# A change to a kernel

A Trainium2 kernel in raw Bass. Each change is traced through the code before it is run; then its result is given, and at the end why.

## The inputs

From the reference program:

~~~python
D_MODEL = 1024
BATCH = 1
SEQ = 512
DEPTH = 1
DEC_BATCH = 1
DEC_SEQ = 512
PAST_LEN = 128
MEM_LEN = 256
MLA_HEADS = 8
QK_NOPE_DIM = 64
QK_ROPE_DIM = 32
V_HEAD_DIM = 64
Q_LORA_RANK = 384
KV_LORA_RANK = 256
MLA_WIDTH = MLA_HEADS * V_HEAD_DIM
FNET_GROUPS = 4
FNET_GROUP_DIM = 128
FNET_WIDTH = FNET_GROUPS * FNET_GROUP_DIM
MIX_WIDTH = MLA_WIDTH + FNET_WIDTH
IN_WIDTH = Q_LORA_RANK + KV_LORA_RANK + QK_ROPE_DIM + FNET_WIDTH
XATTN_HEADS = 4
XATTN_HEAD_DIM = D_MODEL // XATTN_HEADS
D_FF = -(-8 * D_MODEL // (3 * 256)) * 256
ROPE_BASE = 10000.0
Q_BLOCK = 128
NORM_EPS = 1e-6
kernel_name = "hymba_mla_fnet_memory_encoder"
_drawn_inputs = setup_inputs
def setup_inputs(seed: int = 0) -> dict:
    key = jax.random.key(seed)
    ks = jax.random.split(key, 24)
    f32 = jnp.float32
    def w(k, shape, fan_in):
        return jax.random.normal(k, shape, f32) * (fan_in ** -0.5)
    def gain(k, shape):
        return 1.0 + 0.01 * jax.random.normal(k, shape, f32)
    L = DEPTH
    return {
        "x_prompt": jax.random.normal(ks[0], (BATCH, SEQ, D_MODEL), f32),
        "x_sample": jax.random.normal(ks[1], (DEC_BATCH, DEC_SEQ, D_MODEL), f32),
        "mem_prompt": jax.random.normal(ks[2], (BATCH, MEM_LEN, D_MODEL), f32),
        "mem_sample": jax.random.normal(ks[3], (DEC_BATCH, MEM_LEN, D_MODEL), f32),
        "ln_mix_g": gain(ks[4], (L, D_MODEL)),
        "w_in": w(ks[5], (L, D_MODEL, IN_WIDTH), D_MODEL),
        "q_norm_g": gain(ks[6], (L, Q_LORA_RANK)),
        "w_uq": w(ks[7], (L, Q_LORA_RANK, MLA_HEADS * (QK_NOPE_DIM + QK_ROPE_DIM)), Q_LORA_RANK),
        "kv_norm_g": gain(ks[8], (L, KV_LORA_RANK)),
        "w_ukv": w(ks[9], (L, KV_LORA_RANK, MLA_HEADS * (QK_NOPE_DIM + V_HEAD_DIM)), KV_LORA_RANK),
        "w_fnet": w(ks[10], (L, FNET_GROUPS, FNET_GROUP_DIM, FNET_GROUP_DIM), FNET_GROUP_DIM),
        "w_out": w(ks[11], (L, MIX_WIDTH, D_MODEL), MIX_WIDTH),
        "ln_x_g": gain(ks[12], (L, D_MODEL)),
        "mem_norm_g": gain(ks[13], (L, D_MODEL)),
        "w_xq": w(ks[14], (L, D_MODEL, D_MODEL), D_MODEL),
        "w_xkv": w(ks[15], (L, D_MODEL, 2 * D_MODEL), D_MODEL),
        "w_xo": w(ks[16], (L, D_MODEL, D_MODEL), D_MODEL),
        "ln_ffn_g": gain(ks[17], (L, D_MODEL)),
        "w_gate_up": w(ks[18], (L, D_MODEL, 2 * D_FF), D_MODEL),
        "w_down": w(ks[19], (L, D_FF, D_MODEL), D_FF),
        "final_norm_g": gain(ks[20], (D_MODEL,)),
    }
def setup_inputs(seed=0):
    import zlib
    import numpy as np
    out = dict(_drawn_inputs(seed))
    spreads = {}
    factors = {'ln_mix_g': 8.0,
     'q_norm_g': 8.0,
     'kv_norm_g': 8.0,
     'ln_x_g': 8.0,
     'mem_norm_g': 8.0,
     'ln_ffn_g': 8.0,
     'final_norm_g': 5.908}
    for name, (base, spread) in spreads.items():
        noise = np.random.default_rng([zlib.crc32(name.encode()), seed]).standard_normal(out[name].shape)
        drawn = base * np.exp(spread * noise) if base else spread * noise
        out[name] = __import__('jax').numpy.asarray(drawn.astype(out[name].dtype))
    for name, factor in factors.items():
        out[name] = (out[name] * factor).astype(out[name].dtype)
    return out
~~~

## The kernel

This version passes the check below. Parts that the changes do not touch are left out, as marked.

~~~python
from contextlib import ExitStack
import numpy as np
import concourse.bass as bass
from concourse import mybir
F32 = mybir.dt.float32
F32R = mybir.dt.float32r
ALU = mybir.AluOpType
ACT = mybir.ActivationFunctionType
AX = mybir.AxisListType
ds = bass.ds
P = 128
BANK = 512
BANKS = 8
RING = 6
EPS = 1e-6
class Count:
    def __init__(self, sem, per, bias=0):
        self.sem, self.per, self.bias = sem, per, bias
    def at(self, g, n):
        return self.bias + g * self.per + n
def constant_tables(seq, rope_dim, rope_base, gdim):
# ... lines 22 to 31 left out
    norm = 1.0 / np.sqrt(seq * gdim)
    dft = np.stack([np.cos(theta) * norm, -np.sin(theta) * norm], axis=1).reshape(P, -1).astype(f)
    c = np.arange(gdim)
# ... lines 35 to 41 stand in the diff
    QR, KR = w_uq.shape[0], w_ukv.shape[0]
    FG, FD = w_fnet.shape[0], w_fnet.shape[1]
    FW = FG * FD
    ROPE = w_in.shape[1] - QR - KR - FW
    HALF = ROPE // 2
    HEADS = 8
    DQ = w_uq.shape[1] // HEADS
# ... lines 49 to 51 left out
    XH = 4
    XD = D // XH
    FF = w_down.shape[0]
    T = S // P
    MT = M // P
    KD = D // P
    ZW = QR + KR + ROPE
    ZP = ZW // 2
    CQ, CK = QR // P, KR // P
# ... lines 61 to 65 left out
    assert (T, FG, DV, ROOT, KD) == (4, 4, 64, T, 8) and DKV == P and FD == P and CHUNKS % 2 == 1
    OUT_ROWS = [(k + PAIRS) % KD for k in range(KD)]
# ... lines 68 to 74 stand in the diff
             ("q0", T, (w_uq, CQ, 0, QP)),
             ("kv0", T, (w_ukv, CK, 0, BANK)), ("kv1", T, (w_ukv, CK, BANK, BANK)),
             ("q1", T, (w_uq, CQ, QP, QP)),
# ... lines 78 to 84 left out
    for name, count, product in order:
        TEN[name] = tenancies
# ... lines 87 to 95 left out
    NW = len(tiles)
# ... lines 97 to 117 left out
    with ctx:
        nc_base = (nc.sbuf_base + 63) // 64 * 64
        K = 1024
        def at(name, kb, shape, dt=F32):
            return nc.alloc_sbuf_tensor_at(name, shape, dt, offset=nc_base + int(kb * K))
        def sem(name):
            return ctx.enter_context(nc.semaphore(name))
        x_res = at("x_res", 0, [P, G * T, D])
        w_hi = at("w_hi", 32, [P, RING, BANK], F32R)
        w_lo = at("w_lo", 44, [P, RING, BANK], F32R)
        w_raw = at("w_raw", 56, [P, RING, BANK])
        ident = at("ident", 68, [P, P])
        rope = at("rope", 68.5, [P, 2, T, HALF])
        stats = at("stats", 69, [P, 128])
        dft_hi = at("dft_hi", 70, [P, 2, 4, P], F32R)
        dft_lo = at("dft_lo", 74, [P, 2, 4, P], F32R)
        cw_hi = at("cw_hi", 78, [P, FG, 2, P], F32R)
        cw_lo = at("cw_lo", 82, [P, FG, 2, P], F32R)
        act_hi = at("act_hi", 86, [P, KD, S], F32R)
        act_lo = at("act_lo", 102, [P, KD, S], F32R)
        R = 118
        dft_raw = at("dft_raw", R + 77, [P, 2, 4, P])
        chan_raw = at("chan_raw", R + 81, [P, 2, P])
        fnet_raw = at("fnet_raw", R + 82, [P, FG, P])
# ... lines 142 to 147 stand in the diff
        v_hi = at("v_hi", R + 16, [P, FG, S], F32R)
        v_lo = at("v_lo", R + 24, [P, FG, S], F32R)
        f_hi = at("f_hi", R + 32, [P, FG, 4, 2, P], F32R)
# ... lines 151 to 187 left out
        xpt_hi = at("xpt_hi", R + 72, [P, 2, MT, S], F32R)
        xpt_lo = at("xpt_lo", R + 80, [P, 2, MT, S], F32R)
# ... lines 190 to 208 left out
        y_gain = at("y_gain", 174, [P, D])
        ps = ctx.enter_context(nc.psum_tensor("ps", [P, BANKS, BANK], F32))
        mean_sq = stats[:, 0:8]
# ... lines 212 to 217 stand in the diff
        rowinv = stats[:, 56:64]
        half_sq = stats[:, 64:68]
        raw_full = [Count(sem(f"raw_full{s}"), NW // RING * 16) for s in range(RING)]
        w_hi_done = Count(sem("w_hi_done"), NW)
        w_ready = Count(sem("w_ready"), NW, RING)
        w_used = Count(sem("w_used"), NW - len(pass_end))
        psum_full = Count(sem("psum_full"), tenancies, 8)
        psum_free = Count(sem("psum_free"), tenancies, 1)
        const_in = sem("const_in")
        chan_in = sem("chan_in")
        const_mid = sem("const_mid")
        cw_full = sem("cw_full")
        cw_hi_done = sem("cw_hi_done")
        const_ready = sem("const_ready")
        dft_ready = sem("dft_ready")
        x_in = [sem(f"x_in{t}") for t in range(T)]
        x1_in = sem("x1_in")
        ident_in = sem("ident_in")
        gain_n_in = sem("gain_n_in")
        cgain_in = sem("cgain_in")
        mem_in = sem("mem_in")
        xgain_in = sem("xgain_in")
        ffn_gain_in = sem("ffn_gain_in")
# ... lines 241 to 247 stand in the diff
        v_ready = Count(sem("v_ready"), FG)
        u_even = Count(sem("u_even"), FG)
        o1_copied = Count(sem("o1_copied"), FG)
        fodd_hi = Count(sem("fodd_hi"), FG)
        f_ready = Count(sem("f_ready"), FG)
# ... lines 253 to 322 left out
        x22_gained = sem("x22_gained")
        half_eps = sem("half_eps")
# ... lines 325 to 340 stand in the diff
            n += count
        hi_done.per = n
        scale = float(DQ) ** -0.5
        xscale = float(XD) ** -0.5
        def wait_tile_used(eng, g, w):
            if w in pass_end:
                eng.wait_ge(psum_full.sem, psum_full.at(g, pass_end[w]))
            else:
                eng.wait_ge(w_used.sem, w_used.at(g, w + 1 - sum(e < w for e in pass_end)))
        NORM3 = 0
# ... lines 351 to 392 left out
        XS_BANK = [(TEN["xo0"] + i) % BANKS for i in range(4)]
        XT_BANK = [(TEN["xo0"] + i) % BANKS for i in (4, 5)]
        XO_BANK = [(TEN["xo0"] + i) % BANKS for i in (6, 7)]
        QK_BANK = (0, 7)
        S_BANK = (5, 6, 1, 2)
        TV_BANK = 3
        assert S_BANK[1] == S_BANK[0] + 1 and S_BANK[3] == S_BANK[2] + 1
# ... lines 400 to 428 stand in the diff
                    sp.dma_start(m_tok[:, t, :], mem[g, t * P:(t + 1) * P, :]).then_inc(mem_in, 16)
                sp.dma_start(m_gain[:], mem_norm_g.partition_broadcast(P)).then_inc(mem_in, 16)
                sp.dma_start(x_gain[:], ln_x_g.partition_broadcast(P)).then_inc(xgain_in, 16)
# ... lines 432 to 438 stand in the diff
            def first_tile(v):
                q, p = VISITS[v]
# ... lines 441 to 530 left out
        def _(pool):
            pool.sem_inc(w_ready.sem, w_ready.bias)
            pool.sem_inc(y_ready.sem, y_ready.bias)
            def sub(out, whole, hi):
                return nc.gpsimd.tensor_tensor(out, whole, hi.bitcast(F32), ALU.subtract)
            def weight_lo(g, w):
# ... lines 537 to 539 left out
                sub(w_lo[:, s, 0:n], w_raw[:, s, 0:n], w_hi[:, s, 0:n]).then_inc(w_ready.sem, 1)
            def weights_lo(g, name, start=0, stop=None):
                nk = next(p[1] for m, _, p in order if m == name)
# ... lines 543 to 550 stand in the diff
                pool.wait_ge(fodd_hi.sem, fodd_hi.at(g, c + 1))
                sub(f_lo[:, c, 2:4].rearrange("p k r c -> p (k r) c"), f_odd[:, c % 2],
                    f_hi[:, c, 2:4].rearrange("p k r c -> p (k r) c")).then_inc(f_ready.sem, 1)
            def rotate_key(g):
                pool.wait_ge(psum_free.sem, psum_free.at(g, TEN["z1"] + T))
# ... lines 556 to 575 left out
            def head_out(g, h, pair, j, staging):
# ... lines 577 to 582 left out
                sub(act_lo[o, pair, :], y_sum[o, :], act_hi[o, pair, :]).then_inc(y_ready.sem, 1)
                pool.wait_ge(y_ready.sem, y_ready.at(g, h + 1))
            for g in range(G):
# ... lines 586 to 591 stand in the diff
                    weights_lo(g, f"z{i}", 6, 8)
# ... lines 593 to 595 left out
                pool.wait_ge(psum_free.sem, psum_free.at(g, TEN["kv0"] + T))
# ... lines 597 to 677 left out
        def _(act):
            def copy(out, in_):
                return nc.scalar.activation(out, in_, ACT.Copy)
# ... lines 681 to 683 left out
            def weight_hi(g, w):
                n = tiles[w % NW].shape[1]
                s = w % RING
                act.wait_ge(raw_full[s].sem, raw_full[s].at(g, (w // RING + 1) * 16))
                copy(w_hi[:, s, 0:n], w_raw[:, s, 0:n]).then_inc(w_hi_done.sem, 1)
            def weights_hi(g, name, start=0, stop=None):
                nk = next(p[1] for m, _, p in order if m == name)
                for w in range(W[name] + start, W[name] + (nk if stop is None else stop)):
                    wait_tile_used(act, g, w)
                    weight_hi(g, w + RING)
            def square(g, n, src, junk, col, width):
                if n is not None:
                    act.wait_ge(squares.sem, squares.at(g, n))
                return nc.scalar.activation(junk, src, ACT.Square, scale=float(width) ** -0.5,
                                            accum_out=mean_sq[:, col:col + 1]).then_inc(squares.sem, 1)
            def root(g, n, start, cols):
                act.wait_ge(squares.sem, squares.at(g, n))
                nc.scalar.activation(std[:, start:start + cols], mean_sq[:, start:start + cols], ACT.Sqrt,
                                     bias=eps[:, 0:1]).then_inc(stds.sem, 1)
            def hi_out(g, ten, out, in_):
                act.wait_ge(psum_full.sem, psum_full.at(g, ten + 1))
                copy(out, in_).then_inc(hi_done.sem, 1)
            def bank(ten, n=BANK):
                return ps[:, ten % BANKS, 0:n]
# ... lines 708 to 743 left out
            def head_slot(g, h, slot, pair, first=False, scores=True, qk=True):
# ... lines 745 to 756 left out
                if scores:
# ... lines 758 to 780 stand in the diff
                    weights_hi(g, "z0", c, c + 1)
                def fourier_in(c):
                    ten = FA[c]
                    hi_out(g, ten, f_hi[:, c, 0:2].rearrange("p k r c -> p (k r c)"), bank(ten))
                    act.wait_ge(psum_free.sem, psum_free.at(g, ten + 2))
# ... lines 786 to 852 left out
                def x_exp(h):
                    act.wait_ge(xnegated.sem, xnegated.at(g, h + 1))
                    for t in range(T):
                        c = (h % 2) * T + t
                        nc.scalar.activation(xprob[:, h % 2, t, :],
                                             ps[:, XS_BANK[h % 2 * 2 + t // 2], (t % 2) * M:(t % 2 + 1) * M], ACT.Exp,
                                             bias=negmax[:, c:c + 1], scale=xscale,
# ... lines 860 to 867 stand in the diff
                        copy(act_hi[:, 2 * h + d, :], ps[:, XO_BANK[d], :]).then_inc(xo_hi.sem, 1)
                weights_hi(g, "xq1", 0, 4)
# ... lines 870 to 882 left out
                for t in range(T):
                    weights_hi(g, "xo0", t, t + 1)
# ... lines 885 to 891 stand in the diff
                copy(h_hi[p][:, k, :], ps[:, NORM3 + f, :]).then_inc(hi_done.sem, 1)
            for f in range(4):
                first_hi(f)
            act.wait_ge(psum_free.sem, psum_free.at(G, 0))
# ... lines 896 to 1036 left out
        def _(dve):
# ... lines 1038 to 1041 left out
            def sub(out, whole, hi):
                return nc.vector.tensor_tensor(out, whole, hi.bitcast(F32), ALU.subtract)
            def bank(ten, n=BANK):
                return ps[:, ten % BANKS, 0:n]
            def tile4(ten):
                return bank(ten).rearrange("p (a b) -> p a b", b=P)
            def lo_out(g, n, ten, out, in_, hi):
                dve.wait_ge(hi_done.sem, hi_done.at(g, n + 1))
                sub(out, in_, hi).then_inc(psum_free.sem, 1)
            def invert(g, batch, cols, start=0):
                dve.wait_ge(stds.sem, stds.at(g, batch + 1))
                nc.vector.reciprocal(rstd[:, start:start + cols], std[:, start:start + cols]).then_inc(rstds.sem, 1)
                dve.wait_ge(rstds.sem, rstds.at(g, batch + 1))
            def normed(out, src, col, gain):
                return nc.vector.scalar_tensor_tensor(out=out, in0=src, scalar=rstd[:, col:col + 1], in1=gain,
                                                      op0=ALU.mult, op1=ALU.mult)
            def transposed_lo(g, name, t, dst_hi, dst_lo):
                for j in range(2):
# ... lines 1060 to 1073 stand in the diff
                    sub(lo[0:DQ, slot, :], ps[0:DQ, QK_BANK[j], :], hi[0:DQ, slot, :]).then_inc(qk_free.sem, 1)
            def head_max(g, h, slot, half):
# ... lines 1076 to 1136 left out
            def add_to_x(g, name, half):
                for t in range(T):
# ... lines 1139 to 1141 left out
                    nc.vector.tensor_tensor(o, bank(ten), o, ALU.add).then_inc(psum_free.sem, 1)
            for g in range(G):
                def norm_x(g, t, dst, gain, ten_used):
# ... lines 1145 to 1160 stand in the diff
                    ten = FA[c]
                    o = (slice(None), c, slice(0, 2))
                    dve.wait_ge(hi_done.sem, hi_done.at(g, HI["chan01"] + c + 1))
                    sub(f_lo[o].rearrange("p k r c -> p (k r c)"), bank(ten),
                        f_hi[o].rearrange("p k r c -> p (k r c)")).then_inc(psum_free.sem, 1)
# ... lines 1166 to 1181 left out
                for i in range(2):
                    fourier_in(2 * i)
                    fourier_in(2 * i + 1)
# ... lines 1185 to 1191 stand in the diff
                invert(g, 0, 2 * T)
                for t in range(T):
                    a, b = z[:, t, 0:QR], z[:, t, QR:QR + KR]
                    normed(a, a, t, c_gain[:, 0:QR]).then_inc(c_normed.sem, 1)
                    normed(b, b, T + t, c_gain[:, QR:QR + KR]).then_inc(c_normed.sem, 1)
# ... lines 1197 to 1232 left out
                        lo_out(g, HI["mem"] + 2 * t + j, ten, mt_lo[o], tile4(ten), mt_hi[o])
# ... lines 1234 to 1264 left out
                def x_normalise(h):
# ... lines 1266 to 1269 left out
                    for t in range(T):
                        c = (h % 2) * T + t
                        nc.vector.tensor_scalar(xprob[:, h % 2, t, :], xprob[:, h % 2, t, :], rowinv[:, c:c + 1],
# ... lines 1273 to 1280 stand in the diff
                        sub(act_lo[:, 2 * h + d, :], ps[:, XO_BANK[d], :], act_hi[:, 2 * h + d, :]).then_inc(xo_free.sem, 1)
                x_scores(0)
# ... lines 1283 to 1287 left out
                for h in range(XH):
                    if h + 2 < XH:
                        x_scores(h + 2)
                    if h + 1 < XH:
                        x_prob_t(h + 1)
# ... lines 1293 to 1304 stand in the diff
                    dve.wait_ge(w_ready.sem, w_ready.at(G, 4))
                else:
                    dve.wait_ge(w_ready.sem, w_ready.at(G, max(AT[q - 1, p] for p in SUM_OF) + 1))
# ... lines 1308 to 1501 left out
        def _(pe):
# ... lines 1503 to 1509 left out
            def bank(ten, n=BANK):
                return ps[:, ten % BANKS, 0:n]
            def claim(g, ten):
                pe.wait_ge(psum_free.sem, psum_free.at(g, max(ten - BANKS + 1, 0)))
            def by_tokens(g, name, s_hi, s_lo, count, rows=None, before=None, steps=None):
                nk, n = next((p[1], p[3]) for m, _, p in order if m == name)
                for k in steps or range(nk):
                    w = W[name] + k
                    s = w % RING
                    if before and k in before:
                        before[k]()
                    pe.wait_ge(w_ready.sem, w_ready.at(g, w + 1))
                    for t in range(count):
                        if k == 0:
                            claim(g, TEN[name] + t)
                        o = slice(t * P, (t + 1) * P)
                        r = rows[k] if rows else k
                        last = three(bank(TEN[name] + t, n), s_hi[:, r, o], s_lo[:, r, o], w_hi[:, s, 0:n],
                                     w_lo[:, s, 0:n], k == 0, k == nk - 1)
                        if k == nk - 1:
# ... lines 1530 to 1546 stand in the diff
                                     m_lo[:, k, 0:n], k == 0, k == KD - 1)
                        if k == KD - 1:
                            last.then_inc(psum_full.sem, 1)
                    if k < KD - 1:
                        last.then_inc(w_used.sem, 1)
            def transpose_tokens(g, ten0, h_count, src):
                pe.wait_ge(h_ready.sem, h_ready.at(g, h_count))
                for j in range(2):
                    claim(g, ten0 + j)
                    for i in range(4):
# ... lines 1557 to 1577 stand in the diff
                    pe.wait_ge(qk_free.sem, qk_free.at(g, 2 * h + j - 1))
                    for t in range(T):
                        last = nc.tensor.transpose(ps[0:DQ, QK_BANK[j], t * P:(t + 1) * P], src[:, t, :], ident[:])
                    last.then_inc(qk_full.sem, 1)
# ... lines 1582 to 1598 left out
            def head_values(g, h, slot):
                pe.wait_ge(vs_ready.sem, vs_ready.at(g, h + 1))
                for b in range(T):
                    pe.wait_ge(t_free.sem, t_free.at(g, 5 * h + max(b + 1, 3)))
                    out = ps[:, TV_BANK + (5 * slot + 4) % 2, :]
                    nc.tensor.matmul(out, v_st[:, slot, b, :], pt_hi[:, b, :], start=(b == 0), stop=False)
# ... lines 1605 to 1613 stand in the diff
                        claim(g, ten)
                        for i in range(2):
                            o = slice((2 * b + i) * P, (2 * b + i + 1) * P)
                            last = three(ps[:, ten % BANKS, i * 2 * P:(i + 1) * 2 * P], v_hi[:, c, o], v_lo[:, c, o],
                                         cw_hi[:, c].rearrange("p a d -> p (a d)"),
                                         cw_lo[:, c].rearrange("p a d -> p (a d)"), True, True)
                        last.then_inc(psum_full.sem, 1)
                def fourier_positions(c):
# ... lines 1622 to 1625 left out
                    pe.wait_ge(psum_free.sem, psum_free.at(g, FA[c] + 1))
                    for k in range(ROOT):
                        for a in range(2):
                            last = three(ps[:, ten % BANKS, K1[k] * P:(K1[k] + 1) * P], f_hi[:, c, k, a, :],
# ... lines 1630 to 1636 stand in the diff
                for c in range(FG):
                    fourier_positions(c)
                pe.wait_ge(c_normed.sem, c_normed.at(g, 2 * T))
                for f in range(CQ + CK):
                    claim(g, TEN["c"] + f)
                    for t in range(T):
                        last = nc.tensor.transpose(ps[:, (TEN["c"] + f) % BANKS, t * P:(t + 1) * P],
# ... lines 1644 to 1696 left out
                pe.wait_ge(psum_free.sem, psum_free.at(g, TEN["mem"] + 2 * MT))
# ... lines 1698 to 1706 left out
                def x_scores(h):
                    if h >= 2:
                        pe.wait_ge(xexps.sem, xexps.at(g, T * (h - 1)))
                    for p in range(2):
                        for t in range(2 * p, 2 * p + 2):
                            for d in range(2):
                                k = 2 * h + d
                                o = slice(t * P, (t + 1) * P)
                                last = three(ps[:, XS_BANK[h % 2 * 2 + p], (t % 2) * M:(t % 2 + 1) * M], qx_hi[:, k, o],
                                             qx_lo[:, k, o], kx_hi[:, k, :], kx_lo[:, k, :], d == 0, d == 1)
                        last.then_inc(xs_full.sem, 1)
                def x_prob_t(h):
                    pe.wait_ge(xprob_ready.sem, xprob_ready.at(g, T * h + T))
                    for b in range(MT):
# ... lines 1721 to 1733 stand in the diff
                        o = slice(h * XD + d * P, h * XD + (d + 1) * P)
                        for b in range(MT):
                            last = three(ps[:, XO_BANK[d], :], vx_hi[:, b, o], vx_lo[:, b, o], xpt_hi[:, h % 2, b, :],
                                         xpt_lo[:, h % 2, b, :], b == 0, b == MT - 1)
                        last.then_inc(xo_full.sem, 1)
# ... lines 1739 to 1750 left out
                pe.wait_ge(xexps.sem, xexps.at(g, T * XH))
                pe.wait_ge(xo_free.sem, xo_free.at(g, 2 * (XH - 1)))
                def heads_out():
# ... lines 1754 to 1760 stand in the diff
                             "P7": BANK_V, "P4": BANK_V}[p], :]
                pe.wait_ge(w_ready.sem, w_ready.at(G, v + 1))
                if p == "P1":
                    if q < AHEAD:
                        pe.wait_ge(psum_free.sem, psum_free.at(G, NORM3 + bank_x(q) + 1))
# ... lines 1766 to 1785 left out
                for k in range(4):
# ... lines 1787 to 1792 left out
                    last = three(out, w_hi[:, s, o], w_lo[:, s, o], h_hi[p][:, k, :], h_lo[p][:, k, :],
                                 k == 0 and p not in ("P2", "P4"), k == 3, p in ("P2", "P4"))
                last.then_inc(visit_done, 1)
            def second_group(f, bank):
                for t in range(T):
                    last = nc.tensor.transpose(ps[:, bank, t * P:(t + 1) * P],
                                               h3_tok[:, t, f * P:(f + 1) * P], ident[:])
# ... lines 1800 to 1806 stand in the diff
            product(5)
# ... lines 1808 to 1866 left out
                down_tile(len(DOWN) - 1, c, t)
# ... lines 1868 to 1880 stand in the diff
    arrays["final_norm_g"] = np.ascontiguousarray(np.asarray(inputs["final_norm_g"]))
# ... lines 1882 to 1889 left out
~~~

## The check

Each version is built for the chip and then run in the instruction-level simulator with its race detector on. The run must end, and the outputs must be finite and agree with the reference within bounds. A version can fail by a data race, a semaphore race, a deadlock, NaN or inf, wrong values, a read of memory that it has not written, or a refusal by the build. The simulator fills memory that was never written with NaN and refuses most reads of bytes that still belong to an earlier tile.

## Change 1, to the kernel above

~~~diff
--- before.py
+++ after.py
@@ -35,7 +35,7 @@
     phi = 2 * np.pi * ((c[:, None] * c[None, :]) % gdim) / gdim
     chan = np.concatenate([np.cos(phi), np.sin(phi)], axis=1).astype(f)
     return np.ascontiguousarray(np.concatenate([np.eye(P, dtype=f), cos, sin, dft, chan], axis=1))
-def build(nc, x, mem, tables, ln_pair, w_in, q_norm_g, w_uq, kv_norm_g, w_ukv, w_fnet, w_out, ln_x_g,
+def build(nc, x, x_t, mem, tables, ln_pair, ln_cols, w_in, q_norm_g, w_uq, kv_norm_g, w_ukv, w_fnet, w_out, ln_x_g,
           mem_norm_g, w_xq, w_xkv, w_xo, w_gate_up, w_down, final_norm_g, y):
     G, S, D = x.shape
     M = mem.shape[1]
@@ -68,7 +68,7 @@
     tiles, pass_end = [], {}
     W = {}
     TEN = {}
-    order = [("norm1", 2 * T, None), ("u", 4, (w_in, KD, ZW, BANK)),
+    order = [("u", 4, (w_in, KD, ZW, BANK)),
              ("chan01", 4, None), ("z0", T, (w_in, KD, 0, ZP)),
              ("chan23", 4, None), ("z1", T, (w_in, KD, ZP, ZP)),
              ("positions", FG, None), ("c", CQ + CK, None),
@@ -142,6 +142,8 @@
         junk1 = at("junk1", R + 0, [P, T, D])
         gain_n = at("gain_n", R + 32, [P, D])
         h_tok = at("h_tok", R + 40, [P, T, D])
+        xt_raw = at("xt_raw", R + 40, [P, KD, S])
+        rstd_row = at("rstd_row", R + 56, [P, S])
         c_junk = at("c_junk", R + 70, [P, QR])
         u_t = at("u_t", R + 0, [P, FG, S])
         v_f = at("v_f", R + 8, [P, FG, S])
@@ -212,6 +214,7 @@
         std = stats[:, 8:16]
         rstd = stats[:, 16:24]
         eps = stats[:, 24:25]
+        mix_gain = stats[:, 96:96 + KD]
         rowmax = stats[:, 32:40]
         negmax = stats[:, 40:48]
         rowsum = stats[:, 48:56]
@@ -241,7 +244,13 @@
         squares = Count(sem("squares"), 4 * T + MT, T)
         stds = Count(sem("stds"), 4, 1)
         rstds = Count(sem("rstds"), 4, 1)
-        h_ready = Count(sem("h_ready"), 2 * T + MT, T)
+        h_ready = Count(sem("h_ready"), T + MT)
+        cols_in = sem("cols_in")
+        xt_in = [sem(f"xt_in{r}") for r in range(4)]
+        xt_hi = Count(sem("xt_hi"), KD)
+        xt_lo = Count(sem("xt_lo"), KD)
+        row_full = sem("row_full")
+        row_copied = sem("row_copied")
         hi_done = Count(sem("hi_done"), 0)
         v_ready_f = Count(sem("v_ready_f"), FG)
         v_hi_done = Count(sem("v_hi_done"), FG)
@@ -325,16 +334,16 @@
         y22_ready = sem("y22_ready")
         out_ready = sem("out_ready")
         xs_full = Count(sem("xs_full"), 2 * XH)
-        xt_full = Count(sem("xt_full"), MT * XH)
-        xt_hi = Count(sem("xt_hi"), MT * XH)
-        xt_free = Count(sem("xt_free"), MT * XH)
+        xp_full = Count(sem("xp_full"), MT * XH)
+        xp_hi = Count(sem("xp_hi"), MT * XH)
+        xp_free = Count(sem("xp_free"), MT * XH)
         xo_full = Count(sem("xo_full"), 2 * XH)
         xo_hi = Count(sem("xo_hi"), 2 * XH)
         xo_free = Count(sem("xo_free"), 2 * XH)
         out_sent = sem("out_sent")
         HI = {}
         n = 0
-        for name, count in (("norm1", 2 * T), ("chan01", 2), ("chan23", 2), ("positions", FG), ("c", CQ + CK),
+        for name, count in (("chan01", 2), ("chan23", 2), ("positions", FG), ("c", CQ + CK),
                             ("mem", 2 * MT), ("xk0", 4), ("n2t0", 2), ("xk1", 4), ("n2t1", 2), ("xv0", MT),
                             ("n2t2", 2), ("n2t3", 2), ("xv1", MT), ("xq0", 4), ("xq1", 4)):
             HI[name] = n
@@ -400,29 +409,47 @@
         assert TEN["out0"] % BANKS == TEN["kv1"] % BANKS == TEN["xq0"] % BANKS == TEN["xo0"] % BANKS == 5
         LOOPED = (HEADS - 4) // 2
         CW_BANK = BANKS - 2
+        ROW_BANK = CW_BANK - 1
         K1 = [0, 2, 1, 3]
         block = ctx.enter_context(nc.Block())
         @block.sync
         def _(sp):
-            sp.dma_start(ident[:], tables[:, 0:P]).then_inc(ident_in, 16)
-            for t in range(T):
-                sp.dma_start(x_res[:, t, :], x[0, t * P:(t + 1) * P, :]).then_inc(x_in[t], 16)
-            sp.dma_start(gain_n[:], ln_pair[0].partition_broadcast(P)).then_inc(gain_n_in, 16)
+            def load_tile(g, w):
+                sp.wait_ge(w_ready.sem, w_ready.at(g, w - RING + 1))
+                src = tiles[w]
+                sp.dma_start(w_raw[:, w % RING, 0:src.shape[1]], src).then_inc(raw_full[w % RING].sem, 16)
+            def load_xt(g, k):
+                sp.dma_start(xt_raw[:, k, :], x_t[g, k * P:(k + 1) * P, :]).then_inc(xt_in[k % 4], 16)
+            def load_first_tile(w):
+                src = tiles[w]
+                sp.dma_start(w_raw[:, w % RING, 0:src.shape[1]], src).then_inc(raw_full[w % RING].sem, 16)
+            sp.dma_start(stats[:, 96:96 + KD], ln_cols[:, :]).then_inc(cols_in, 16)
+            for k in range(KD):
+                if k >= 4:
+                    sp.wait_ge(xt_in[k % 4], 16)
+                load_xt(0, k)
+                if k < RING:
+                    load_first_tile(k)
+                else:
+                    load_tile(0, k)
+                if 1 <= k <= T:
+                    t = k - 1
+                    sp.dma_start(x_res[:, t, :], x[0, t * P:(t + 1) * P, :]).then_inc(x_in[t], 16)
+                if k == 5:
+                    sp.dma_start(ident[:], tables[:, 0:P]).then_inc(ident_in, 16)
             c0 = P + 2 * T * HALF
             sp.dma_start(chan_raw[:].rearrange("p a c -> p (a c)"),
                          tables[:, c0 + 8 * P:c0 + 10 * P]).then_inc(chan_in, 16)
             sp.dma_start(fnet_raw[:], w_fnet.rearrange("g c d -> c g d")).then_inc(chan_in, 16)
+            for w in range(KD, KD + 4):
+                load_tile(0, w)
             sp.dma_start(dft_raw[:].rearrange("p a k n -> p (a k n)"), tables[:, c0:c0 + 8 * P]).then_inc(const_in, 16)
             sp.dma_start(rope[:].rearrange("p a t h -> p (a t h)"), tables[:, P:c0]).then_inc(const_in, 16)
-            def load_tile(g, w):
-                sp.wait_ge(w_ready.sem, w_ready.at(g, w - RING + 1))
-                src = tiles[w]
-                sp.dma_start(w_raw[:, w % RING, 0:src.shape[1]], src).then_inc(raw_full[w % RING].sem, 16)
             for g in range(G):
                 sp.wait_ge(psum_full.sem, psum_full.at(g, -2 * T + 1))
                 sp.dma_start(c_gain[:, 0:QR], q_norm_g.partition_broadcast(P)).then_inc(cgain_in, 16)
                 sp.dma_start(c_gain[:, QR:QR + KR], kv_norm_g.partition_broadcast(P)).then_inc(cgain_in, 16)
-                for w in range(W["out0"] + 2 * RING):
+                for w in range(KD + 4 if g == 0 else 0, W["out0"] + 2 * RING):
                     load_tile(g, w)
                 sp.wait_ge(y_ready.sem, y_ready.at(g, HEADS))
                 for t in range(MT):
@@ -432,7 +459,13 @@
                 for w in range(W["out0"] + 2 * RING, NW):
                     if w == W["xo0"] + RING:
                         sp.wait_ge(xs_full.sem, xs_full.at(g, 2 * XH))
-                        sp.dma_start(gain_n[:], ln_pair[g].partition_broadcast(P)).then_inc(gain_n_in, 16)
+                        if g == 0:
+                            for k in range(KD):
+                                if k >= 4:
+                                    sp.wait_ge(xt_in[k % 4], 16 * 3)
+                                load_xt(1, k)
+                        else:
+                            sp.dma_start(gain_n[:], ln_pair[1].partition_broadcast(P)).then_inc(gain_n_in, 16)
                     load_tile(g, w)
             sp.wait_ge(psum_full.sem, psum_full.at(G, -2 * T + 1))
             sp.dma_start(gain3[:], ln_pair[1].partition_broadcast(P)).then_inc(ffn_gain_in, 16)
@@ -543,8 +576,6 @@
                 for w in range(W[name] + start, W[name] + (nk if stop is None else stop)):
                     weight_lo(g, w + RING)
             pool.wait_ge(eps_set, 1)
-            pool.wait_ge(const_mid, 1)
-            sub(dft_lo[:], dft_raw[:], dft_hi[:]).then_inc(dft_ready, 1)
             for w in range(RING):
                 weight_lo(0, w)
             def odd_lo(g, c):
@@ -586,6 +617,9 @@
                 weights_lo(g, "u")
                 for i in range(2):
                     weights_lo(g, f"z{i}", 0, 4)
+                    if g == 0 and i == 0:
+                        pool.wait_ge(const_mid, 1)
+                        sub(dft_lo[:], dft_raw[:], dft_hi[:]).then_inc(dft_ready, 1)
                     odd_lo(g, 2 * i)
                     weights_lo(g, f"z{i}", 4, 6)
                     odd_lo(g, 2 * i + 1)
@@ -758,23 +792,39 @@
                     head_exp(g, h + 1, 1 - slot, (2, 3))
                     head_normalise(g, h + 1, 1 - slot)
                     head_value(g, h + 1, 1 - slot)
-            for t in range(T):
-                act.wait_ge(x_in[t], 16)
-                square(0, None, x_res[:, t, :], junk1[:, t, :], t, D)
-            root(0, 0, 0, T)
-            act.wait_ge(const_in, 2 * 16)
-            copy(dft_hi[:], dft_raw[:]).then_inc(const_mid, 1)
-            for w in range(RING):
-                weight_hi(0, w)
-            act.wait_ge(cw_full, 2)
-            for a in range(2):
-                copy(cw_hi[:, :, a, :], ps[:, CW_BANK + a, :].rearrange("p (g d) -> p g d", g=FG)).then_inc(cw_hi_done, 1)
+            def column_hi(g, k):
+                act.wait_ge(xt_in[k % 4], 16 * (2 * g + k // 4 + 1))
+                if g > 0:
+                    wait_tile_used(act, g - 1, W["xo1"] + k)
+                nc.scalar.activation(act_hi[:, k, :], xt_raw[:, k, :], ACT.Copy,
+                                     scale=mix_gain[:, k:k + 1]).then_inc(xt_hi.sem, 1)
+            act.wait_ge(cols_in, 16)
+            for k in range(RING):
+                column_hi(0, k)
+                weight_hi(0, k)
+                if 1 <= k <= T:
+                    t = k - 1
+                    act.wait_ge(x_in[t], 16)
+                    square(0, None, x_res[:, t, :], junk1[:, t, :], t, D)
+                if k == T:
+                    root(0, 0, 0, T)
+            for k in range(RING, KD):
+                column_hi(0, k)
+                weights_hi(0, "u", k - RING, k - RING + 1)
             for t in range(T):
                 act.dma_start(x_res[:, T + t, :], x[1, t * P:(t + 1) * P, :]).then_inc(x1_in, 16)
             for g in range(G):
-                for f in range(KD):
-                    hi_out(g, TEN["norm1"] + f, act_hi[:, f, :], bank(TEN["norm1"] + f))
-                weights_hi(g, "u")
+                weights_hi(g, "u", KD - RING if g == 0 else 0, KD - 1)
+                act.wait_ge(row_full, g + 1)
+                copy(rstd_row[:], ps[:, ROW_BANK, :]).then_inc(row_copied, 1)
+                weights_hi(g, "u", KD - 1, KD)
+                if g == 0:
+                    act.wait_ge(cw_full, 2)
+                    for a in range(2):
+                        copy(cw_hi[:, :, a, :], ps[:, CW_BANK + a, :].rearrange("p (g d) -> p g d", g=FG)
+                             ).then_inc(cw_hi_done, 1)
+                    act.wait_ge(const_in, 2 * 16)
+                    copy(dft_hi[:], dft_raw[:]).then_inc(const_mid, 1)
                 for c in range(FG):
                     act.wait_ge(v_ready_f.sem, v_ready_f.at(g, c + 1))
                     copy(v_hi[:, c, :], v_f[:, c, :]).then_inc(v_hi_done.sem, 1)
@@ -860,8 +910,8 @@
                                              accum_out=rowsum[:, c:c + 1]).then_inc(xexps.sem, 1)
                 def x_prob_t(h):
                     for b in range(MT):
-                        act.wait_ge(xt_full.sem, xt_full.at(g, MT * h + b + 1))
-                        copy(xpt_hi[:, h % 2, b, :], ps[:, XT_BANK[b], :]).then_inc(xt_hi.sem, 1)
+                        act.wait_ge(xp_full.sem, xp_full.at(g, MT * h + b + 1))
+                        copy(xpt_hi[:, h % 2, b, :], ps[:, XT_BANK[b], :]).then_inc(xp_hi.sem, 1)
                 def x_out(h):
                     for d in range(2):
                         act.wait_ge(xo_full.sem, xo_full.at(g, 2 * h + d + 1))
@@ -885,7 +935,10 @@
                     square(g, None, x_res[:, g * -T + (T + t), :], junk1[:, t, :], t, D)
                 root(g, 4 * T + MT, 0, T)
                 weights_hi(g, "xo0", T, KD)
-                weights_hi(g, "xo1")
+                for k in range(KD):
+                    weights_hi(g, "xo1", k, k + 1)
+                    if g == 0:
+                        column_hi(1, k)
             def first_hi(f):
                 p, k = ("P1", "P2")[f // 4], f % 4
                 act.wait_ge(psum_full.sem, psum_full.at(G, NORM3 + f + 1))
@@ -1060,14 +1113,15 @@
                     ten = TEN[name] + j
                     o = (slice(None), slice(4 * j, 4 * j + 4), slice(t * P, (t + 1) * P))
                     lo_out(g, HI[name] + j, ten, dst_lo[o], tile4(ten), dst_hi[o])
-            dve.wait_ge(gain_n_in, 16)
-            invert(0, -1, T)
-            for t in range(T):
-                normed(h_tok[:, t, :], x_res[:, t, :], t, gain_n[:]).then_inc(h_ready.sem, 1)
-            for a in range(2):
-                dve.wait_ge(cw_hi_done, a + 1)
-                sub(cw_lo[:, :, a, :], ps[:, CW_BANK + a, :].rearrange("p (g d) -> p g d", g=FG),
-                    cw_hi[:, :, a, :]).then_inc(const_ready, 1)
+            def column_lo(g, k):
+                dve.wait_ge(xt_hi.sem, xt_hi.at(g, k + 1))
+                nc.vector.scalar_tensor_tensor(out=act_lo[:, k, :], in0=xt_raw[:, k, :], scalar=mix_gain[:, k:k + 1],
+                                               in1=act_hi[:, k, :].bitcast(F32), op0=ALU.mult,
+                                               op1=ALU.subtract).then_inc(xt_lo.sem, 1)
+            for k in range(KD):
+                column_lo(0, k)
+                if k == T:
+                    invert(0, -1, T)
             def head_qk(g, h, slot):
                 for j, (hi, lo) in enumerate(((qt_hi, qt_lo), (kt_hi, kt_lo))):
                     dve.wait_ge(qk_hi.sem, qk_hi.at(g, 2 * h + j + 1))
@@ -1145,16 +1199,19 @@
                     if ten_used is not None:
                         dve.wait_ge(psum_full.sem, psum_full.at(g, ten_used))
                     normed(dst, x_res[:, g * T + t, :], t, gain).then_inc(h_ready.sem, 1)
-                for f in range(KD):
-                    ten = TEN["norm1"] + f
-                    lo_out(g, HI["norm1"] + f, ten, act_lo[:, f, :], bank(ten), act_hi[:, f, :])
+                dve.wait_ge(row_copied, g + 1)
                 for c in range(FG):
                     ten = TEN["u"] + c
                     dve.wait_ge(psum_full.sem, psum_full.at(g, ten + 1))
-                    nc.vector.tensor_copy(u_t[:, c, :], bank(ten)).then_inc(psum_free.sem, 1)
+                    nc.vector.tensor_tensor(u_t[:, c, :], bank(ten), rstd_row[:], ALU.mult).then_inc(psum_free.sem, 1)
                 dve.wait_ge(psum_free.sem, psum_free.at(g, TEN["u"] + FG))
                 for c in range(FG):
                     butterflies(g, c)
+                if g == 0:
+                    for a in range(2):
+                        dve.wait_ge(cw_hi_done, a + 1)
+                        sub(cw_lo[:, :, a, :], ps[:, CW_BANK + a, :].rearrange("p (g d) -> p g d", g=FG),
+                            cw_hi[:, :, a, :]).then_inc(const_ready, 1)
                 for c in range(FG):
                     butterflies_lo(g, c)
                 def fourier_in(c):
@@ -1185,7 +1242,10 @@
                     for t in range(T):
                         ten = TEN[f"z{i}"] + t
                         dve.wait_ge(psum_full.sem, psum_full.at(g, ten + 1))
-                        nc.vector.tensor_copy(z[:, t, i * ZP:(i + 1) * ZP], bank(ten, ZP)).then_inc(psum_free.sem, 1)
+                        if g == 0 and i == 0 and t == 0:
+                            dve.wait_ge(dft_ready, 1)
+                        nc.vector.tensor_scalar(z[:, t, i * ZP:(i + 1) * ZP], bank(ten, ZP), rstd[:, t:t + 1], None,
+                                                ALU.mult).then_inc(psum_free.sem, 1)
                 fourier_out(0)
                 fourier_out(1)
                 dve.wait_ge(cgain_in, (g + 1) * 32)
@@ -1273,8 +1333,8 @@
                                                 None, ALU.mult).then_inc(xprob_ready.sem, 1)
                 def x_prob_t(h):
                     for b in range(MT):
-                        dve.wait_ge(xt_hi.sem, xt_hi.at(g, MT * h + b + 1))
-                        sub(xpt_lo[:, h % 2, b, :], ps[:, XT_BANK[b], :], xpt_hi[:, h % 2, b, :]).then_inc(xt_free.sem, 1)
+                        dve.wait_ge(xp_hi.sem, xp_hi.at(g, MT * h + b + 1))
+                        sub(xpt_lo[:, h % 2, b, :], ps[:, XT_BANK[b], :], xpt_hi[:, h % 2, b, :]).then_inc(xp_free.sem, 1)
                 def x_out(h):
                     for d in range(2):
                         dve.wait_ge(xo_hi.sem, xo_hi.at(g, 2 * h + d + 1))
@@ -1293,12 +1353,18 @@
                     if h + 2 < XH:
                         x_normalise(h + 2)
                     x_out(h)
-                dve.wait_ge(gain_n_in, (g + 2) * 16)
                 invert(g, 3, T)
-                for t in range(T):
-                    normed(h_tok[:, t, :], x_res[:, g * -T + (T + t), :], t, gain_n[:]).then_inc(h_ready.sem, 1)
+                if g == 1:
+                    dve.wait_ge(gain_n_in, 16)
+                    for t in range(T):
+                        normed(h_tok[:, t, :], x_res[:, t, :], t, gain_n[:]).then_inc(h_ready.sem, 1)
                 add_to_x(g, "xo0", 0)
+                if g == 0:
+                    for k in range(KD - 1):
+                        column_lo(1, k)
                 add_to_x(g, "xo1", 1)
+                if g == 0:
+                    column_lo(1, KD - 1)
             def weight_sums(q):
                 dve.wait_ge(gu_in[q % 2], 16 * (q // 2 + 1))
                 if q == 0:
@@ -1530,17 +1596,19 @@
                             last.then_inc(psum_full.sem, 1)
                     if k < nk - 1:
                         last.then_inc(w_used.sem, 1)
-            def by_features(g, name, m_hi, m_lo, n, split=None, before=None):
+            def by_features(g, name, m_hi, m_lo, n, first=False, before=None):
                 for k in range(KD):
                     w = W[name] + k
                     s = w % RING
                     pe.wait_ge(w_ready.sem, w_ready.at(g, w + 1))
                     if before and k in before:
                         before[k]()
-                    if split is not None:
-                        pe.wait_ge(psum_free.sem, psum_free.at(g, split + k + 1))
+                    if first:
+                        pe.wait_ge(xt_lo.sem, xt_lo.at(g, k + 1))
                     for f in range(4):
-                        if k == 0:
+                        if k == 0 and first and g > 0:
+                            pe.wait_ge(psum_free.sem, psum_free.at(g, f - 4))
+                        if k == 0 and not first:
                             claim(g, TEN[name] + f)
                         o = slice(f * P, (f + 1) * P)
                         last = three(bank(TEN[name] + f, n), w_hi[:, s, o], w_lo[:, s, o], m_hi[:, k, 0:n],
@@ -1557,21 +1625,14 @@
                         o = slice((4 * j + i) * P, (4 * j + i + 1) * P)
                         last = nc.tensor.transpose(ps[:, (ten0 + j) % BANKS, i * P:(i + 1) * P], src[:, o], ident[:])
                     last.then_inc(psum_full.sem, 1)
-            def transpose_features(g, ten0, h_count, src, before=None):
+            def transpose_features(g, ten0, h_count, src):
                 pe.wait_ge(h_ready.sem, h_ready.at(g, h_count))
                 for f in range(KD):
-                    if before and f in before:
-                        before[f]()
                     claim(g, ten0 + f)
                     for t in range(T):
                         last = nc.tensor.transpose(ps[:, (ten0 + f) % BANKS, t * P:(t + 1) * P],
                                                    src[:, t, f * P:(f + 1) * P], ident[:])
                     last.then_inc(psum_full.sem, 1)
-            pe.wait_ge(ident_in, 16)
-            pe.wait_ge(chan_in, 2 * 16)
-            for a in range(2):
-                nc.tensor.matmul(ps[:, CW_BANK + a, :], chan_raw[:, a, :], fnet_raw[:].rearrange("p g d -> p (g d)"),
-                                 start=True, stop=True).then_inc(cw_full, 1)
             def head_transposes(g, h):
                 pe.wait_ge(staged.sem, staged.at(g, 2 * h + 2))
                 for j, src in enumerate((q_st, k_st)):
@@ -1605,9 +1666,23 @@
                     last = nc.tensor.matmul(out, v_st[:, slot, b, :], pt_lo[:, b, :], start=False, stop=(b == T - 1))
                 last.then_inc(t_full.sem, 1)
             for g in range(G):
-                transpose_features(g, TEN["norm1"], 0, h_tok, before={CW_BANK: lambda: pe.wait_ge(const_ready, 2)})
-                by_features(g, "u", act_hi, act_lo, S, split=TEN["norm1"])
+                def row_of_rstd():
+                    pe.wait_ge(ident_in, 16)
+                    pe.wait_ge(rstds.sem, rstds.at(g, 0))
+                    claim(g, ROW_BANK)
+                    for t in range(T):
+                        last = nc.tensor.matmul(ps[:, ROW_BANK, t * P:(t + 1) * P],
+                                                rstd[:, t:t + 1].broadcast_to([P, P]), ident[:], start=True, stop=True)
+                    last.then_inc(row_full, 1)
+                by_features(g, "u", act_hi, act_lo, S, first=True, before={KD - 1: row_of_rstd})
+                def channel_weights():
+                    pe.wait_ge(chan_in, 2 * 16)
+                    for a in range(2):
+                        nc.tensor.matmul(ps[:, CW_BANK + a, :], chan_raw[:, a, :],
+                                         fnet_raw[:].rearrange("p g d -> p (g d)"),
+                                         start=True, stop=True).then_inc(cw_full, 1)
                 def fourier_channels(c):
+                    pe.wait_ge(const_ready, 2)
                     pe.wait_ge(v_ready.sem, v_ready.at(g, c + 1))
                     for b in range(2):
                         ten = FA[c] + b
@@ -1630,7 +1705,8 @@
                                          f_lo[:, c, k, a, :], dft_hi[:, a, k, :], dft_lo[:, a, k, :],
                                          a == 0, a == 1)
                     last.then_inc(psum_full.sem, 1)
-                by_tokens(g, "z0", act_hi, act_lo, T, before={4: lambda: fourier_channels(0),
+                by_tokens(g, "z0", act_hi, act_lo, T, before={**({1: channel_weights} if g == 0 else {}),
+                                                              4: lambda: fourier_channels(0),
                                                               6: lambda: fourier_channels(1)})
                 by_tokens(g, "z1", act_hi, act_lo, T, before={3: lambda: fourier_channels(2),
                                                               5: lambda: fourier_channels(3)})
@@ -1721,13 +1797,13 @@
                         if h == 0:
                             pe.wait_ge(psum_free.sem, psum_free.at(g, TEN["xq1"] + b + 1))
                         if h >= 1:
-                            pe.wait_ge(xt_free.sem, xt_free.at(g, MT * (h - 1) + b + 1))
+                            pe.wait_ge(xp_free.sem, xp_free.at(g, MT * (h - 1) + b + 1))
                         for t in range(T):
                             last = nc.tensor.transpose(ps[:, XT_BANK[b], t * P:(t + 1) * P],
                                                        xprob[:, h % 2, t, b * P:(b + 1) * P], ident[:])
-                        last.then_inc(xt_full.sem, 1)
+                        last.then_inc(xp_full.sem, 1)
                 def x_out(h):
-                    pe.wait_ge(xt_free.sem, xt_free.at(g, MT * h + MT))
+                    pe.wait_ge(xp_free.sem, xp_free.at(g, MT * h + MT))
                     for d in range(2):
                         if h >= 1:
                             pe.wait_ge(xo_free.sem, xo_free.at(g, 2 * (h - 1) + d + 1))
@@ -1754,7 +1830,7 @@
                     pe.wait_ge(xo_free.sem, xo_free.at(g, 2 * XH))
                 by_tokens(g, "xo0", act_hi, act_lo, T, before={KD - 2: heads_out})
                 by_tokens(g, "xo1", act_hi, act_lo, T)
-            transpose_features(G, NORM3, 0, h_tok)
+            transpose_features(G, NORM3, T, h_tok)
             def product(v):
                 q, p = VISITS[v]
                 out = ps[:, {"P1": bank_x(q), "P2": bank_x(q), "P6": BANK_Y, "P5": BANK_Z, "P3": BANK_W,
@@ -1800,7 +1876,7 @@
                 last.then_inc(b1_full, 1)
             for v in range(5):
                 product(v)
-            pe.wait_ge(h_ready.sem, h_ready.at(G, T))
+            pe.wait_ge(h_ready.sem, h_ready.at(G, 2 * T))
             for k in range(4):
                 pe.wait_ge(psum_free.sem, psum_free.at(G, NORM3 + B12_BANK[k] + 1))
                 second_group(k, B12_BANK[k])
@@ -1868,13 +1944,16 @@
 def kernel(**inputs):
     import concourse.bacc as bacc
     from concourse.bass_utils import run_bass_kernel_spmd
+    x = np.stack([np.asarray(inputs["x_prompt"])[0], np.asarray(inputs["x_sample"])[0]])
     arrays = {
-        "x": np.stack([np.asarray(inputs["x_prompt"])[0], np.asarray(inputs["x_sample"])[0]]),
+        "x": x,
+        "x_t": np.ascontiguousarray(x.transpose(0, 2, 1)),
         "mem": np.stack([np.asarray(inputs["mem_prompt"])[0], np.asarray(inputs["mem_sample"])[0]]),
     }
     G, S, D = arrays["x"].shape
     arrays["tables"] = constant_tables(S, 32, 10000.0, 128)
     arrays["ln_pair"] = np.stack([np.asarray(inputs["ln_mix_g"])[0], np.asarray(inputs["ln_ffn_g"])[0]])
+    arrays["ln_cols"] = np.ascontiguousarray(np.asarray(inputs["ln_mix_g"])[0].reshape(-1, P).T)
     for name in ("w_in", "q_norm_g", "w_uq", "kv_norm_g", "w_ukv", "w_fnet", "w_out", "ln_x_g",
                  "mem_norm_g", "w_xq", "w_xkv", "w_xo", "w_gate_up", "w_down"):
         arrays[name] = np.ascontiguousarray(np.asarray(inputs[name])[0])
~~~

### Trace

1. Hunks in order.
- `build` gains `x_t`, `ln_cols`; `norm1` leaves `order` and `HI`, so tenancies fall by 8.
- New SBUF: `xt_raw` at R+40 (16 KiB), `rstd_row` at R+56 (2 KiB), `mix_gain` = stats columns 96 to 103.
- Semaphores: `h_ready` becomes 8 → T+MT per group, no bias; `cols_in`, `xt_in[4]`, `xt_hi`, `xt_lo`, `row_full`, `row_copied` are new; the old `xt_*` become `xp_*`.
- SP: start order changes; the transposed x of group 1 loads at `W["xo0"] + RING`.
- Pool: `dft_lo` moves into z0. ACT: `column_hi`, row copy, later `cw_hi`/`dft_hi`.
- DVE: `column_lo`, `u_t` times `rstd_row`, `cw_lo` later, `z` times `rstd`.
- PE: `by_features(first=True)`, `row_of_rstd` in bank 5, `channel_weights` in banks 6 and 7.
- Host arrays added.

2. Arguments and algebra. The arrays go x, x_t, mem, tables, ln_pair, ln_cols, as in the signature. `ln_cols[p, k]` is g[k*128+p], the feature of partition p in `xt_raw[:, k]`. The removed value was x*rstd*gain; now x*gain enters the products. `u` has tokens along the free axis, so it takes a row of rstd; `z` has tokens on partitions, so it takes `rstd[:, t:t+1]`. Both products are linear, so the values agree.

3. Operands. `column_hi` is an ACTIVATE Copy with a [P,1] scale; the Trainium skill's ScalarE page allows scale as a per-partition pointer. `column_lo` computes x*gain − hi with all tensors in SBUF. `u_t` has one PSUM and one SBUF input, within the PSUM page's limit of one PSUM tensor input for VectorE. The row matmul has a stationary operand of 128 copies of rstd and `ident` moving: out[m, n] = rstd[n]. Each of its four outputs is a single start/stop matmul in distinct columns, so clearing bits loses no sum.

4. Do `xt_in` values mix? Group 0: k=0..3 bring 16; SP waits 16 before k=4..7, giving 32. ACT waits 16 for k=3 and 32 for k=4. Group 1: 48, then SP waits 48, then 64; ACT waits 16*(2+0+1)=48 and 64. One DMA per semaphore is in flight, since ACT consumed 32 long before `xs_full`.

5. Start-up liveness. SP at k=6 waits `w_ready` 6+1=7: pool's `weight_lo(0,0)`, fed by ACT's `weight_hi(0,0)`, which needs only loads already issued. ACT at k=6 then waits `w_used` 1: PE's step 0 needs `w_ready` 7 and `xt_lo` 1. DVE's `column_lo(0,0)` needs `xt_hi` 1. At k=4 ACT issues `root` before `weight_hi(0,4)`; x_in[3] was issued by SP at k=4. `invert(0,-1,T)` waits stds 1. SP's tiles 8 to 11 need at most `w_ready` 12, the count from pool's first RING tiles. No cycle.

6. End of u in group 0. `row_of_rstd` waits `rstds.at(0,0)` = 1 and `psum_free.at(0,0)` = 1, the standing bias that every claim also waits for (its increment is in left-out lines). ACT runs `weights_hi("u", 2, 7)`, producing tiles 8 to 12, then `row_full`, the copy, and `u` tile 7 for tile 13. DVE waits `row_copied`, writes `u_t`, frees banks 0 to 3. PE's z0 step 0 claims 8+t, at(0,1+t), hence these frees. Before step 1 it runs `channel_weights`; ACT's wait for `cw_full` 2 is therefore met. DVE runs butterflies, then waits `cw_hi_done`, then subtracts.

7. Can step 4 of z0 block this? `fourier_channels(0)` waits `const_ready` 2 and `v_ready` 1. The former needs step 0 only; the latter needs ACT's `v_hi`, issued after `dft_hi`, which waits `const_in`, whose DMAs SP issues after tile 11. Steps 1 to 3 use tiles 9 to 11, already converted. ACT's `weights_hi(z0, c)` for c=0..3 waits for tiles PE uses before step 4. The chain advances.

8. DVE's `dft_ready` wait at z0, t=0: pool needs tiles 14 to 17 and `const_mid`, both supplied by ACT without DVE's z. The dft update precedes `odd_lo`, and DVE's fourier_in precedes z. The visible order has no return edge. PE reads of `dft_lo` at positions are also ordered: z0's `psum_free` increments follow the DVE wait, and z1's last claim (ten 19) waits for 12, all z0 frees.

9. Bank conflicts. Row bank 5 is next written by chan ten 5, claimed at count 0. Could PE overwrite before ACT copies? `fourier_channels` waits `v_ready`, downstream of `row_copied`. Banks 6 and 7 are covered by `const_ready`. Group 1's u: f=0 waits at(1,−4). The last eight tenancies occupy banks 5,6,7,0,1,2,3,4, so bank 0 is index N−5, freed at count N−4; f=1..3 need −3..−1. Exact.

10. Group 1 columns over `act_hi`. `column_hi(1,k)` waits for `W["xo1"]+k`, via `w_used` or, for k=7, `pass_end`; PE's xo1 reads row k at step k. `column_lo` follows through `xt_hi`. Does DVE's `column_lo(1,0..6)` before `add_to_x(xo1)` starve PE? xo1 t=3 claims ten xo0+7, count xo0, already freed before. Tile NW is fetched by SP after `psum_full.at(1,-7)`, xo0's first result. ACT and PE advance alternately.

11. Overlays. `xt_raw` R+40..56 meets `f_hi` R+32..48: ACT writes that only after chan products, after PE waited all eight `xt_lo`. `u_t` over `junk1` is ordered by stds. `rstd_row` is read before DVE's wait on `psum_free` for u; any fourier buffer over it is written later. Group 1's `xt_raw` load waits `xs_full` 8, all score products complete. Which x-attention buffers lie at R+40..56 is left out; the old `gain_n` load at R+32 after the same wait is consistent with score operands there, but does not settle it.

12. Is rstd stable? `invert(0,3)` writes group 1's values; group 1 z uses them before `invert(1,0)`. PE's read precedes `row_copied`, hence that overwrite. `rstds.at(1,0)` = 5 counts exactly.

13. Counts: `h_ready` gets MT+T per group; at(G,T)=12+4=16 after group 1's `h_tok`, and at(G,2T)=20 for the tail. `gain_n` now loads once, matched by 16. `HI["chan01"]` is 0 and `hi_done.per` follows. Tenancies drop by a whole 8, so banks and the mod-8 assertion hold.

14. Weighing: no fault follows from the printed lines. The riskiest access is the early group-1 load into `xt_raw`, guarded by `sp.wait_ge(xs_full.sem, xs_full.at(g, 2 * XH))`, with unseen layout as the residue. The column overwrite closes on `wait_tile_used(act, g - 1, W["xo1"] + k)`. The forecast is a pass.

Verdict before the run: it passes the check (chance of passing: 82 in 100).

### Result

The version passed the check.

## Why change 1 passed

A near version deadlocked:

~~~text
DeadlockException: Deadlock detected!
simulate(): machine quiescent with 18 timeline(s) still parked — deadlock:
  core 0 I-10420: parked on SemWait { wait: SyncWait { sync_type: semaphore, id: 107, ant_name: Some("w_ready"), wait_mode: sem_ge_imm, wait_value: Some(127), wait_reg: None }, receive_overhead_ns: 12 }
  core 0 I-1620: parked on SemWait { wait: SyncWait { sync_type: semaphore, id: 106, ant_name: Some("w_hi_done"), wait_mode: sem_ge_imm, wait_value: Some(121), wait_reg: None }, receive_overhead_ns: 35 }
[cut]
~~~

From that version to this one:

~~~diff
--- before.py
+++ after.py
@@ -815,8 +815,8 @@
                 act.dma_start(x_res[:, T + t, :], x[1, t * P:(t + 1) * P, :]).then_inc(x1_in, 16)
             for g in range(G):
-                if g == 0:
-                    weights_hi(g, "u", KD - RING, KD)
+                weights_hi(g, "u", KD - RING if g == 0 else 0, KD - 1)
                 act.wait_ge(row_full, g + 1)
                 copy(rstd_row[:], ps[:, ROW_BANK, :]).then_inc(row_copied, 1)
+                weights_hi(g, "u", KD - 1, KD)
                 if g == 0:
                     act.wait_ge(cw_full, 2)
@@ -826,6 +826,4 @@
                     act.wait_ge(const_in, 2 * 16)
                     copy(dft_hi[:], dft_raw[:]).then_inc(const_mid, 1)
-                else:
-                    weights_hi(g, "u")
                 for c in range(FG):
                     act.wait_ge(v_ready_f.sem, v_ready_f.at(g, c + 1))
~~~

The tight place is ACT's wait `act.wait_ge(row_full, g + 1)`. PE raises `row_full` only at step `KD - 1` = 7 of `u`, after steps 0 to 6. Conversion runs RING = 6 tiles ahead, so on entering group 1 tiles 0 to 5 are covered; tile 6 comes only from `weights_hi(1, "u", 0, 1)`.

The passing version runs `weights_hi(g, "u", KD - RING if g == 0 else 0, KD - 1)` before the wait. Each trip needs one tile used by PE, and PE can use tiles 0 to 6 without `rstd_row`. The trip for tile 7 follows the copy.

The near version gave group 1 no conversions before the wait; its `weights_hi(g, "u")` stood after it. ACT waits for `row_full` 2 and PE for tile 6: a cycle.

The message fits: `w_ready` 127 and `w_hi_done` 121 differ by the bias 6, and both give position 7 of group 1 if NW = 114 (NW is inferred). 121 is then likely Pool waiting for ACT's tile 6; 127 is likely PE's step 6 or SP's `load_tile(1, 12)`, whose waits are equal. The message names no engine.

The rule, from the code: one engine's queue must issue what a wait depends on before that wait.

On a chip. No chip run of this version is shown, and a pass in the simulator leaves that open.

The trace in hindsight. The decisive place, the `row_full` wait in group 1, was never traced: step 6 runs group 0 alone, and step 10 ends at "ACT and PE advance alternately". The pass was thus foreseen without closing the near version's risk.

Step 1 is false: "`h_ready` becomes 8 → T+MT"; the old count was `2 * T + MT` = 10 with bias T, the new is 6. Step 5 is false: "At k=4 ACT issues `root` before `weight_hi(0,4)`"; `weight_hi(0, k)` stands earlier in the same trip, and liveness is unharmed.

Step 11 rested on the left-out layout, step 6's bias on left-out increments. The pass settles both doubts for the simulator.

To carry over. When a wait is put into an engine's queue inside a loop over groups, trace a later group too: list the weight tiles the awaited step consumes and check that this engine issues each conversion before the wait.
